# A change to a kernel

A Trainium2 kernel in raw Bass. Each change is traced through the code before it is run; then its result is given, and at the end why.

## The inputs

From the reference program:

~~~python
D_MODEL = 1024
BATCH = 1
SEQ = 128
DEPTH = 1
DEC_BATCH = 1
DEC_SEQ = 1024
PAST_LEN = 128
GRID_W = 64
MIX_W = D_MODEL
GLA_WIDTH = 512
GLA_HEADS = 4
GLA_DK = 64
GLA_DV = 128
GLA_LORA = 16
GLA_GATE_NORM = 16.0
GLA_CHUNK = 64
SWA_WIDTH = 512
SWA_HEAD_DIM = 64
SWA_HEADS = 8
SWA_KV_HEADS = 2
SWA_GROUP = 4
WINDOW = 128
ATTN_BLOCK = 128
ROPE_BASE = 10000.0
N_EXPERTS = 64
TOP_K = 8
N_EXPERT_GROUPS = 8
TOPK_GROUPS = 4
EXPERT_FF = 128
SHARED_FF = 256
ROUTED_SCALE = 2.5
EPS = 1e-6
IN_SIZES = (256, 256, 512, 512, 32, 512, 128, 128)
IN_COLS = 2336
kernel_name = "hybrid_gla_swa_moe_diffusion_step"
_drawn_inputs = setup_inputs
def setup_inputs(seed: int = 0) -> dict:
    key = jax.random.key(seed)
    ks = jax.random.split(key, 32)
    L, D = DEPTH, D_MODEL
    def nrm(k, shape, scale):
        return jax.random.normal(k, shape, jnp.float32) * scale
    return {
        "x_prompt": nrm(ks[0], (BATCH, SEQ, D), 1.0),
        "x_sample": nrm(ks[1], (DEC_BATCH, DEC_SEQ, D), 1.0),
        "c": nrm(ks[2], (DEC_BATCH, D), 1.0),
        "cache_swa_k": nrm(ks[3], (DEC_BATCH, L, PAST_LEN, SWA_KV_HEADS, SWA_HEAD_DIM), 1.0),
        "cache_swa_v": nrm(ks[4], (DEC_BATCH, L, PAST_LEN, SWA_KV_HEADS, SWA_HEAD_DIM), 1.0),
        "state_gla_fwd": nrm(ks[5], (DEC_BATCH, L, GLA_HEADS, GLA_DK, GLA_DV), 0.5),
        "state_gla_bwd": nrm(ks[6], (DEC_BATCH, L, GLA_HEADS, GLA_DK, GLA_DV), 0.5),
        "c_ctx": nrm(ks[7], (D,), 1.0),
        "w_ada": nrm(ks[8], (L, D, 6 * D), 0.5 * D ** -0.5),
        "b_ada": nrm(ks[9], (L, 6 * D), 0.02),
        "norm_attn_g": 1.0 + nrm(ks[10], (L, D), 0.05),
        "norm_ffn_g": 1.0 + nrm(ks[11], (L, D), 0.05),
        "w_in": nrm(ks[12], (L, D, IN_COLS), D ** -0.5),
        "gla_wa_f": nrm(ks[13], (L, GLA_LORA, GLA_HEADS * GLA_DK), GLA_LORA ** -0.5),
        "gla_ba_f": nrm(ks[14], (L, GLA_HEADS * GLA_DK), 0.1),
        "gla_wa_b": nrm(ks[15], (L, GLA_LORA, GLA_HEADS * GLA_DK), GLA_LORA ** -0.5),
        "gla_ba_b": nrm(ks[16], (L, GLA_HEADS * GLA_DK), 0.1),
        "gla_norm_g": 1.0 + nrm(ks[17], (L, GLA_DV), 0.05),
        "swa_sink": nrm(ks[18], (L, SWA_HEADS), 0.5),
        "w_out": nrm(ks[19], (L, MIX_W, D), MIX_W ** -0.5),
        "router_w": nrm(ks[20], (L, D, N_EXPERTS), D ** -0.5),
        "router_bias": nrm(ks[21], (L, N_EXPERTS), 0.01),
        "exp_w_gate": nrm(ks[22], (L, N_EXPERTS, D, EXPERT_FF), D ** -0.5),
        "exp_w_up": nrm(ks[23], (L, N_EXPERTS, D, EXPERT_FF), D ** -0.5),
        "exp_w_down": nrm(ks[24], (L, N_EXPERTS, EXPERT_FF, D), EXPERT_FF ** -0.5),
        "sh_w_gate": nrm(ks[25], (L, D, SHARED_FF), D ** -0.5),
        "sh_w_up": nrm(ks[26], (L, D, SHARED_FF), D ** -0.5),
        "sh_w_down": nrm(ks[27], (L, SHARED_FF, D), SHARED_FF ** -0.5),
        "final_norm_g": 1.0 + nrm(ks[28], (D,), 0.05),
    }
def setup_inputs(seed=0):
    import zlib
    import numpy as np
    out = dict(_drawn_inputs(seed))
    spreads = {}
    factors = {'state_gla_fwd': 8.0, 'state_gla_bwd': 8.0, 'gla_norm_g': 2.678, 'swa_sink': 8.0}
    for name, (base, spread) in spreads.items():
        noise = np.random.default_rng([zlib.crc32(name.encode()), seed]).standard_normal(out[name].shape)
        drawn = base * np.exp(spread * noise) if base else spread * noise
        out[name] = jnp.asarray(drawn.astype(out[name].dtype))
    for name, factor in factors.items():
        out[name] = (out[name] * factor).astype(out[name].dtype)
    return out
~~~

## The kernel

This version passes the check below. Parts that the changes do not touch are left out, as marked.

~~~python
from contextlib import ExitStack
import concourse.bass as bass
from concourse import mybir
F32 = mybir.dt.float32
BF16 = mybir.dt.bfloat16
I32 = mybir.dt.int32
ALU = mybir.AluOpType
ACT = mybir.ActivationFunctionType
AX = mybir.AxisListType
P = 128
D = 1024
KD = D // P
NT = 9
T = NT * P
EPS = 1e-6
HEADS = 4
DK, DV = 64, 128
FF = 128
FS = 256
NE = 64
# ... lines 21 to 23 left out
def cond_of(t):
    return 0 if t == 0 else 1
def project(nc, dram, keep):
    with ExitStack() as ctx:
        def sb(name, shape, dt=F32):
            return ctx.enter_context(nc.sbuf_tensor(name, shape, dt))
        def sem(name):
            return nc.alloc_semaphore(name)
# ... lines 32 to 47 left out
        NB = 3
# ... lines 49 to 56 left out
        ssq_done, std_done, rstd_done, xn_done = sem("ssq_done"), sem("std_done"), sem("rstd_done"), sem("xn_done")
        xT_done, hT_act, hT_dve = sem("xT_done"), sem("hT_act"), sem("hT_dve")
        proj_done, evac_act, evac_dve = sem("proj_done"), sem("evac_act"), sem("evac_dve")
        out_done = sem("kv_out_done")
# ... lines 61 to 65 left out
        def landed(eng, n):
            eng.wait_ge(ring_in[n % RING], 16 * (n // RING + 1))
        outs = []
        for kind, what in items:
# ... lines 70 to 99 left out
        block = ctx.enter_context(nc.Block())
        @block.sync
        def _(sp):
            for n, (kind, what) in enumerate(items):
                if n == 0:
                    sp.dma_start(vec[:], dram["vectors"]).then_inc(vec_in, 16)
                    sp.dma_start(keep["ident"][:], dram["ident"]).then_inc(ident_in, 16)
                if n >= RING:
                    used(sp, n - RING)
                c0, cn = (what * 512, 512) if kind == "ada" else what
                src = w_ada if kind == "ada" else w_in
                sp.dma_start(ring[n % RING][:, :, 0:cn], src[:, :, c0:c0 + cn]).then_inc(ring_in[n % RING], 16)
                if n == 1:
                    for t in range(NX):
                        sp.dma_start(xin[:, t, :], dram["x"](t)).then_inc(x_in[t], 16)
                if n == 4:
                    for t in range(NX, NT):
                        sp.wait_ge(xn_done, t - NX + 1)
                        sp.dma_start(xin[:, t % NX, :], dram["x"](t)).then_inc(x_in[t % NX], 16)
            kv0 = outs.index(("kv", 0, 0))
            sp.wait_ge(evac_act if by_act(kv0) else evac_dve, evacs_before(kv0 + 1, by_act(kv0)))
            sp.dma_start(dram["new_k"], keep["kv"][:, 0, 0:128]).then_inc(out_done, 16)
            sp.dma_start(dram["new_v"], keep["kv"][:, 0, 128:256]).then_inc(out_done, 16)
            sp.wait_ge(out_done, 32)
        @block.tensor
        def _(pe):
            pe.wait_ge(vec_in, 16)
            pe.wait_ge(ident_in, 16)
            pe.transpose(vecps, vec[:], keep["ident"][0:V_ROWS, 0:V_ROWS]).then_inc(vecT_done, 1)
# ... lines 129 to 144 left out
            def xT(t):
# ... lines 146 to 151 left out
                last.then_inc(xT_done, 1)
            TURNED_BEFORE = {0: range(5), 1: (5, 6), 2: (7, 8)}
            k = 0
            for n, (kind, what) in enumerate(items):
# ... lines 156 to 166 left out
                for kk in range(k, len(outs)):
                    if outs[kk][0] != kind:
                        break
                    _, m, t = outs[kk]
# ... lines 171 to 175 left out
                    if kk >= NB:
                        a = by_act(kk - NB)
                        pe.wait_ge(evac_act if a else evac_dve, evacs_before(kk - NB + 1, a))
# ... lines 179 to 193 left out
        def hT_half(act, t):
            act.wait_ge(xT_done, t + 1)
# ... lines 196 to 203 left out
        def _(act):
            act.wait_ge(vec_cols, 2)
            act.wait_ge(cond_zero, 1)
            act.activation(condT[:, :, 0:2].rearrange("p j k -> p k j"),
                           keep["vcol"][:, 0:16].rearrange("p (k j) -> p k j", k=2), ACT.Silu).then_inc(cond_done, 1)
            act.wait_ge(cond_done, 1)
            act.activation(keep["condT"][:], condT[:, :, 0:2], ACT.Copy)
            for t in range(NT):
                act.wait_ge(x_in[t % NX], 16 * (t // NX + 1))
                if t >= 1:
                    act.wait_ge(ssq_done, t)
                act.activation(junk[:], xin[:, t % NX, :], ACT.Square, accum_out=ssq[:, t:t + 1]).then_inc(ssq_done, 1)
                act.wait_ge(ssq_done, t + 1)
                act.activation(std[:, t:t + 1], ssq[:, t:t + 1], ACT.Sqrt, scale=1.0 / D,
                               bias=keep["eps"][:]).then_inc(std_done, 1)
                if t >= 2:
                    hT_half(act, t - 2)
            hT_half(act, NT - 2)
            hT_half(act, NT - 1)
            for k, (kind, m, t) in enumerate(outs):
                if by_act(k):
                    act.wait_ge(proj_done, k + 1)
                    act.activation(dest(kind, m, t), source(kind, k), ACT.Silu if kind == "gg" else ACT.Copy,
                                   scale=scale_of(kind, m)).then_inc(evac_act, 1)
        @block.vector
        def _(dve):
# ... lines 230 to 236 left out
            def norm(t):
                dve.wait_ge(std_done, t + 1)
                dve.reciprocal(rstd[:, t:t + 1], std[:, t:t + 1]).then_inc(rstd_done, 1)
                dve.wait_ge(rstd_done, t + 1)
                if t >= 2:
                    dve.wait_ge(xT_done, t - 1)
                dve.tensor_scalar(xn[:, t % 2, :], xin[:, t % NX, :], rstd[:, t:t + 1], None, ALU.mult).then_inc(xn_done, 1)
            def hT_low(t):
                dve.wait_ge(xT_done, t + 1)
# ... lines 246 to 262 left out
            dve.tensor_tensor(keep["mod"][:, 0:16, :], modps[:, 0:16, :],
                              bada[:, 0:16].unsqueeze(2).to_broadcast([P, 16, 2]), ALU.add).then_inc(mod_cols, 1)
# ... lines 265 to 279 left out
def linear_attention(nc, dram, keep):
    with ExitStack() as ctx:
        def sb(name, shape, dt=F32):
            return ctx.enter_context(nc.sbuf_tensor(name, shape, dt))
        def ps(name, shape):
            return ctx.enter_context(nc.psum_tensor(name, shape, F32))
        def sem(name):
            return nc.alloc_semaphore(name)
# ... lines 288 to 312 left out
        S = sb("S", [P, 4, NT, P])
# ... lines 314 to 340 left out
        block = ctx.enter_context(nc.Block())
        @block.sync
        def _(sp):
            sp.wait_ge(zeroed, 1)
            for strip in range(4):
                sp.dma_start(wab[32 * strip:32 * strip + 16, 0:256], dram["gla_wa_f"]).then_inc(const_in, 16)
                sp.dma_start(wab[32 * strip + 16:32 * strip + 32, 256:512], dram["gla_wa_b"]).then_inc(const_in, 16)
            sp.dma_start(mask[:], dram["gla_mask"]).then_inc(const_in, 16)
            sp.dma_start(normg[:], dram["gla_norm_g"].to_broadcast([P, P])).then_inc(const_in, 16)
            sp.dma_start(S0[:, 0:2, :], dram["state_f"].rearrange("(m p) v -> p m v", p=P)).then_inc(const_in, 16)
            sp.dma_start(S0[:, 2:4, :], dram["state_b"].rearrange("(m p) v -> p m v", p=P)).then_inc(const_in, 16)
            sp.wait_ge(s_done, 4)
            sp.dma_start(dram["new_f"].rearrange("(m p) v -> p m v", p=P), S[:, 0:2, 0, :]).then_inc(state_out, 16)
            sp.dma_start(dram["new_b"].rearrange("(m p) v -> p m v", p=P), S[:, 2:4, 0, :]).then_inc(state_out, 16)
            sp.wait_ge(state_out, 32)
        @block.tensor
        def _(pe):
# ... lines 358 to 436 left out
            for n, t in enumerate(range(1, NT)):
# ... lines 438 to 440 left out
                for half in range(2):
                    for d in range(2):
                        m = 2 * d + half
                        edge = t == (1, NT - 1)[d]
                        for h in range(2):
                            rows = slice(DK * h, DK * h + DK)
# ... lines 447 to 451 left out
        def _(act):
# ... lines 453 to 509 left out
        def _(pool):
# ... lines 511 to 533 left out
            for t in range(NT):
                g3 = keep["gg"][:, t, :].rearrange("p (h v) -> p h v", h=HEADS)
                pool.tensor_tensor(g3, g3, normg[:].unsqueeze(1).to_broadcast([P, HEADS, DV]), ALU.mult).then_inc(gate_done, 1)
        @block.vector
        def _(dve):
# ... lines 539 to 550 left out
            def cumulate(u):
# ... lines 552 to 564 left out
                else:
# ... lines 566 to 568 left out
                    dve.tensor_tensor(c3, c3, tot.to_broadcast([P, G, P]), ALU.add).then_inc(cum_done, 1)
                    dve.wait_ge(cum_done, u + 1)
                for f, size in ((FKD, 8), (F64, 64), (F32L, 32), (F16, 16)):
                    n = 2 * size
                    cv = c.rearrange("p (n b) -> p n b", b=n)
                    at = size - 1 if m < 2 else size
                    last = dve.tensor_tensor(fac[b][:, f, :].rearrange("p (n b) -> p n b", b=n), cv,
                                             cv[:, :, at:at + 1].to_broadcast([P, W // n, n]), ALU.subtract)
                at = P - 1 if m < 2 else 0
# ... lines 578 to 644 left out
def window_attention(nc, dram, keep):
    with ExitStack() as ctx:
        def sb(name, shape, dt=F32):
            return ctx.enter_context(nc.sbuf_tensor(name, shape, dt))
        def ps(name, shape):
            return ctx.enter_context(nc.psum_tensor(name, shape, F32))
        def sem(name):
            return nc.alloc_semaphore(name)
        NH, HD = 8, 64
# ... lines 654 to 676 left out
        zero = sb("zero_row", [P, D])
        zeroed, sums_zero = sem("zero_made"), sem("sums_zero")
# ... lines 679 to 698 left out
        def width(t):
            return P * sum(n for _, _, n in windows(t))
        def values(slot, g):
            cols = slice(P + g * HD, P + g * HD + HD)
            if slot == 0:
                return cv[:, g * HD:(g + 1) * HD]
            return keep["kv"][:, slot % 9, cols]
        block = ctx.enter_context(nc.Block())
        @block.sync
        def _(sp):
            sp.dma_start(ck[:], dram["cache_k"]).then_inc(const_in, 16)
            sp.dma_start(cv[:], dram["cache_v"]).then_inc(const_in, 16)
            sp.dma_start(rope[:], dram["rope"]).then_inc(const_in, 16)
            sp.dma_start(bias[:], dram["band"]).then_inc(const_in, 16)
            sp.dma_start(sink[:], dram["sink"].to_broadcast([P, NH])).then_inc(const_in, 16)
            for i in range(ITEMS):
                if i >= RING:
                    sp.wait_ge(ada_done, i - RING + 1)
                c0 = FIRST * P + i * 512
# ... lines 718 to 727 stand in the diff
            pool.wait_ge(const_in, 80)
            for n, t in enumerate(range(1, NT)):
                if n >= 2:
                    pool.wait_ge(qT_done, n)
                    pool.wait_ge(kT_done, n + 1)
                r = rq[n % 2]
                for src, dst, heads in ((keep["qs"][:, t, :], slice(0, 512), 8), (keep["kv"][:, t, 0:128], slice(512, 640), 2)):
                    cos = rope[:, t - 1, 0, :].unsqueeze(1).to_broadcast([P, heads, HD])
                    o3 = r[:, dst].rearrange("p (h d) -> p h d", d=HD)
                    pool.tensor_tensor(o3, src.rearrange("p (h d) -> p h d", d=HD), cos, ALU.mult)
                    x4 = src.rearrange("p (h a b d) -> p h a b d", a=2, b=2, d=16)
                    t4 = rt[:, dst].rearrange("p (h a b d) -> p h a b d", a=2, b=2, d=16)
                    s4 = rope[:, t - 1, 1, :].rearrange("p (a b d) -> p a b d", a=2, b=2)
                    for b in range(2):
                        last = pool.tensor_tensor(t4[:, :, :, b, :], x4[:, :, :, 1 - b, :],
                                                  s4[:, :, b, :].unsqueeze(1).to_broadcast([P, heads, 2, 16]), ALU.mult)
                last.then_inc(rope_step, 1)
                pool.wait_ge(rope_step, n + 1)
                pool.tensor_tensor(r[:], r[:], rt[:], ALU.add).then_inc(rope_done, 1)
                pool.wait_ge(rope_done, n + 1)
        @block.tensor
        def _(pe):
            turned = [0]
            def turn_k(slot):
                if turned[0]:
                    pe.wait_ge(kT_kept, turned[0])
                src = {0: ck[:], 9: keep["kv"][:, 0, 0:P]}.get(slot)
                if src is None:
                    pe.wait_ge(rope_done, slot)
                    src = rq[(slot - 1) % 2][:, 512:640]
                pe.transpose(ps_k[:, 0:P], src, keep["ident"][:]).then_inc(kT_done, 1)
                turned[0] += 1
            def turn_q(t):
# ... lines 761 to 766 left out
                for r in range(4):
                    last = pe.transpose(ps_q[:, r * P:(r + 1) * P], src[:, r * P:(r + 1) * P], keep["ident"][:])
                last.then_inc(qT_done, 1)
            def scores(m):
# ... lines 771 to 775 left out
                for c, slot, tiles in windows(t):
                    for g in range(2):
                        rows = slice(HD * g, HD * g + HD)
                        last = pe.matmul(ps_s[g][:, c:c + tiles * P], qT[t % NQ][rows, r, :],
                                         kT[rows, slot * P:(slot + tiles) * P], start=True, stop=True)
                last.then_inc(s_done, 1)
            def turn_p(n):
# ... lines 783 to 786 left out
                for c in range(0, width(t), P):
                    last = pe.transpose(ps_p[n % 2][:, c:c + P], sc[n % NP_][:, c:c + P], keep["ident"][:])
                last.then_inc(pT_done, 1)
            def output(n):
# ... lines 791 to 794 left out
                slots = [s + i for _, s, n_ in windows(t) for i in range(n_)]
                for i, slot in enumerate(slots):
                    last = pe.matmul(ps_o[t % 2][:, h * HD:(h + 1) * HD], prT[n % 4][:, i * P:(i + 1) * P],
                                     values(slot, h // 4), start=(i == 0), stop=(i == len(slots) - 1))
# ... lines 799 to 845 left out
        def _(act):
# ... lines 847 to 851 left out
            def keep_k(i, slot):
                act.wait_ge(kT_done, i + 1)
                act.activation(kT[:, slot * P:(slot + 1) * P], ps_k[:, 0:P], ACT.Copy).then_inc(kT_kept, 1)
# ... lines 855 to 891 left out
        def _(dve):
# ... lines 893 to 920 left out
            def finish(t):
# ... lines 922 to 925 left out
                dve.tensor_tensor(keep["qs"][:, t, :].rearrange("p (h d) -> p h d", d=HD),
                                  ps_o[t % 2][:].rearrange("p (h d) -> p h d", d=HD),
                                  rden[:, t, :].unsqueeze(2).to_broadcast([P, NH, HD]), ALU.mult).then_inc(att_done, 1)
# ... lines 929 to 947 left out
HALF = P // 2
NBMAX = 104
TAB = NBMAX + 4
SUM_ROWS = T + P
NOWHERE = 1 << 20
def out_and_route(nc, dram, keep):
    with ExitStack() as ctx:
        def sb(name, shape, dt=F32):
            return ctx.enter_context(nc.sbuf_tensor(name, shape, dt))
        def ps(name, shape):
            return ctx.enter_context(nc.psum_tensor(name, shape, F32))
        def sem(name):
            return nc.alloc_semaphore(name)
# ... lines 961 to 966 left out
        rows = sb("rows", [P, 3, 2, D])
# ... lines 968 to 972 left out
        before = sb("before", [P, GE * GE])
# ... lines 974 to 1001 left out
        slot = rof[:, 1024:1024 + NT * NE].rearrange("p (t e) -> p t e", e=NE)
# ... lines 1003 to 1019 left out
        ps_r = ps("ps_r4", [P, 512])
# ... lines 1021 to 1028 left out
        dve_step, gx_done, ssq_done, ln_done, rstd_done = sem("dve_step4"), sem("gx_done"), sem("ssq2_done"), sem("ln2_done"), sem("rstd2_done")
# ... lines 1030 to 1033 left out
        down_done, t_done, x_done = sem("down6"), sem("t6_done"), sem("x6_done")
# ... lines 1035 to 1041 left out
        block = ctx.enter_context(nc.Block())
        @block.sync
        def _(sp):
            sp.dma_start(wo[:], dram["w_out"].rearrange("(j p) n -> p j n", p=P)).then_inc(w_in, 16)
            sp.dma_start(rw[:], dram["router_w"].rearrange("(p j) n -> p j n", j=KD)).then_inc(w_in, 16)
            for t in range(NT):
                sp.dma_start(keep["x1"][:, t, :], dram["x"](t)).then_inc(x_in[t], 16)
            sp.dma_start(rb[:], dram["router_bias"].to_broadcast([P, NE])).then_inc(const_in, 16)
            sp.dma_start(before[:], dram["before"].to_broadcast([P, GE * GE])).then_inc(const_in, 16)
            sp.dma_start(upperf[:], dram["upper"]).then_inc(const_in, 16)
            sp.dma_start(iota[:], dram["iota"].to_broadcast([P, P])).then_inc(const_in, 16)
            sp.dma_start(rcol[:], dram["route_cols"]).then_inc(const_in, 16)
            for t in range(NT):
                sp.wait_ge(h2_done, t + 1)
                sp.dma_start(dram["h2"][t * P:(t + 1) * P, :], h2[t % 2][:]).then_inc(h2_out[t % 2], 16)
                if t == NT - 3:
                    sp.wait_ge(mixT_done, NT)
                    sp.dma_start(wgu[:, 0, :], dram["sh_w_gate"].rearrange("(p j) f -> p (j f)", j=KD)).then_inc(wgu_in, 16)
                    sp.dma_start(wgu[:, 1, :], dram["sh_w_up"].rearrange("(p j) f -> p (j f)", j=KD)).then_inc(wgu_in, 16)
                    sp.dma_start(wd, dram["sh_w_down"].rearrange("(k p) n -> p k n", p=P)).then_inc(wd_in, 16)
            sp.wait_ge(h2_out[0], 16 * 5)
            sp.wait_ge(h2_out[1], 16 * 4)
        @block.tensor
        def _(pe):
# ... lines 1066 to 1200 left out
        def _(act):
# ... lines 1202 to 1207 left out
            def square(t):
                act.wait_ge(x1_done, t + 1)
                act.activation(h2[t % 2][:], keep["x1"][:, t, :], ACT.Square, accum_out=ssq[:, t:t + 1]).then_inc(ssq_done, 1)
                act.wait_ge(ssq_done, t + 1)
                act.activation(lnm[:, t:t + 1], ssq[:, t:t + 1], ACT.Ln, scale=1.0 / D, bias=keep["eps"][:]).then_inc(ln_done, 1)
                act.wait_ge(ln_done, t + 1)
                act.activation(rstd[:, t:t + 1], lnm[:, t:t + 1], ACT.Exp, scale=-0.5).then_inc(rstd_done, 1)
# ... lines 1215 to 1218 left out
            def logit_exp(t):
                act.wait_ge(r_done, t + 1)
                act.activation(gate[:, t, :], ps_r[:, 0:NE], ACT.Exp, scale=-1.0).then_inc(exp_done, 1)
# ... lines 1222 to 1253 left out
        def _(pool):
            for t in range(NT):
                pool.wait_ge(sc_done, t + 1)
                pool.tensor_tensor(h2[t % 2][:], h2[t % 2][:], rows[:, 2, cond_of(t), :], ALU.add).then_inc(h2_done, 1)
# ... lines 1258 to 1265 left out
            def add_shared(t):
                pool.wait_ge(t_done, t + 1)
                pool.tensor_tensor(keep["x1"][:, t, :], keep["x1"][:, t, :], t6[t % 2], ALU.add).then_inc(x_done, 1)
# ... lines 1269 to 1281 left out
        def _(dve):
# ... lines 1283 to 1300 left out
            def residual(t):
# ... lines 1302 to 1306 left out
                dve.tensor_tensor(h2[t % 2][:], ps_o[:].rearrange("p n k -> p (n k)"), rows[:, 0, c, :], ALU.mult).then_inc(gx_done, 1)
# ... lines 1308 to 1310 left out
            def scale(t):
                dve.wait_ge(rstd_done, t + 1)
                dve.scalar_tensor_tensor(out=h2[t % 2][:], in0=keep["x1"][:, t, :], scalar=rstd[:, t:t + 1],
                                         in1=rows[:, 1, cond_of(t), :], op0=ALU.mult, op1=ALU.mult).then_inc(sc_done, 1)
# ... lines 1315 to 1318 left out
            def pick(t):
# ... lines 1320 to 1342 left out
                mask = gm[:].unsqueeze(2).to_broadcast([P, GE, GE])
# ... lines 1344 to 1357 left out
                step(dve.tensor_tensor(eq[:], sel[:].unsqueeze(1).to_broadcast([P, TOPK, NE]),
                                       best[:].unsqueeze(2).to_broadcast([P, TOPK, NE]), ALU.is_equal))
                step(dve.tensor_tensor(eq[:], eq[:], e.unsqueeze(1).to_broadcast([P, TOPK, NE]), ALU.mult))
# ... lines 1361 to 1366 left out
            def keep_shared(t):
                dve.wait_ge(down_done, t + 1)
                if t >= 2:
                    dve.wait_ge(x_done, t - 1)
                dve.tensor_tensor(t6[t % 2], ps_o[:].rearrange("p n k -> p (n k)"), keep["g2"][:, cond_of(t), :], ALU.mult).then_inc(t_done, 1)
            def slots():
                dve.wait_ge(rank_done, 1)
                step(dve.tensor_scalar(nbi, ps_n[1][:, NE:2 * NE], float(HALF - 1), None, ALU.add))
# ... lines 1375 to 1379 left out
                step(dve.tensor_scalar(start, start, float(HALF), 1.0, ALU.mult, ALU.add))
                dve.tensor_tensor(slot[:, 0:8, :], ps_n[0].rearrange("p (t e) -> p t e", e=NE),
                                  start.unsqueeze(1).to_broadcast([P, 8, NE]), ALU.add)
                step(dve.tensor_tensor(slot[:, 8, :], ps_n[1][:, 0:NE], start, ALU.add))
                step(dve.tensor_tensor(slot, slot, M[:], ALU.mult))
                for t in range(NT):
                    last = dve.max(s8[:, t, :], slot[:, t, :])
# ... lines 1387 to 1393 left out
            def places(t):
                if t >= 2:
                    dve.wait_ge(tab_done, t - 1)
                dve.tensor_tensor(entry[t % 2][:, :, 0, :], iota[:, 0:TAB].unsqueeze(1).to_broadcast([P, TOPK, TAB]),
                                  b8[:, t, :].unsqueeze(2).to_broadcast([P, TOPK, TAB]), ALU.is_equal)
                dve.tensor_tensor(place[t % 2], iota[:].unsqueeze(1).to_broadcast([P, TOPK, P]),
                                  r8[:, t, :].unsqueeze(2).to_broadcast([P, TOPK, P]), ALU.is_equal).then_inc(place_done, 1)
# ... lines 1401 to 1417 left out
            def write_table():
                tab = keep["tab"]
                dve.wait_ge(tab_done, NT)
                token = ps_tab[:, 0, :]
                dve.tensor_copy(tab[:, :, 2].bitcast(F32), ps_tab[:, 1, :])
                step(dve.tensor_scalar(empty, token, 0.0, float(NOWHERE), ALU.is_equal, ALU.mult))
                step(dve.scalar_tensor_tensor(out=tab[:, :, 0], in0=empty, scalar=-1.0, in1=token, op0=ALU.add, op1=ALU.add))
                step(dve.tensor_scalar(empty, token, 0.0, spare, ALU.is_equal, ALU.mult))
                step(dve.scalar_tensor_tensor(out=tab[:, :, 1], in0=empty, scalar=shift, in1=token, op0=ALU.add, op1=ALU.add))
            mix_half(0)
            for t in range(NT):
                if t + 1 < NT:
                    mix_half(t + 1)
                residual(t)
                scale(t)
                if t >= 1:
                    h_half(t - 1)
# ... lines 1435 to 1463 left out
def experts(nc, dram, keep):
    with ExitStack() as ctx:
        def sb(name, shape, dt=F32):
            return ctx.enter_context(nc.sbuf_tensor(name, shape, dt))
        def ps(name, shape):
            return ctx.enter_context(nc.psum_tensor(name, shape, F32))
        def sem(name):
            return nc.alloc_semaphore(name)
        NW = 8
        AHEAD = 4
        FOURS = NBMAX // 4
        w = sb("w_exp", [P, NW * 3, D])
        buf = keep["mix"]
        x = [buf[:, i * D:(i + 1) * D] for i in range(4)]
# ... lines 1478 to 1484 stand in the diff
        own_gu = [sb(f"own_gu{i}", [P, 2, D]) for i in range(2)]
        own_d = sb("own_d", [P, D])
        ps_x = ps("ps_x5", [P, D])
        ps_g = [ps(f"ps_g5_{i}", [P, 512]) for i in range(2)]
        ps_h = ps("ps_h5", [P, 512])
        ps_y = ps("ps_y5", [P, D])
# ... lines 1491 to 1496 stand in the diff
        xT_done, xT_act, xT_dve = sem("xT5_done"), sem("xT5_act"), sem("xT5_dve")
        gu_done, silu_done, h_done, hT_done, hT_kept = sem("gu_done"), sem("silu_done"), sem("h_done"), sem("hT_done"), sem("hT_kept")
        down_done, y_act, y_dve = sem("down_done"), sem("y_act"), sem("y_dve")
        own_gu_done, own_d_done = sem("own_gu_done"), sem("own_d_done")
        wg = dram["exp_w_gate"].rearrange("(e p j) f -> e p (j f)", p=P, j=KD)
# ... lines 1502 to 1513 left out
        def expert_of(eng, b, half):
            return eng.value_load(keep["bexp"][0:1, bass.ds(b * 2 + half, 1)], min_val=0, max_val=NE - 1)
        block = ctx.enter_context(nc.Block())
        @block.sync
        def _(sp):
            def issue(e, slot):
                for k, src in enumerate((wg, wu, wd)):
                    sp.dma_start(w[:, 3 * slot + k, :], src[e, :, :]).then_inc(w_in[slot], 16)
            def ready(o, i):
                sp.wait_ge(w_in[i], (o + 1) * 48)
                sp.sem_inc(w_ready, 1)
            def replace(o, i, wait=True):
                if wait:
                    last = sp.value_load(keep["bend"][0:1, bass.ds(o * NW + (i - 1), 1)], min_val=0, max_val=NBMAX)
# ... lines 1528 to 1550 left out
        @block.gpsimd
        def _(pool):
            def gather(k, b):
                pool.tensor_copy(gi[k][:], keep["tab"][:, b, 0:1]).then_inc(gi_done, 1)
                pool.wait_ge(gi_done, b + 1)
                pool.sem_inc(passed, 1)
# ... lines 1557 to 1581 stand in the diff
                pool.wait_ge(x_in[k], before + 32)
        @block.tensor
        def _(pe):
            def turn_x(k, b, n):
                pe.wait_ge(x_in[k], n * 16 + 16)
                for j in range(KD):
                    last = pe.transpose(ps_x[:, j * P:(j + 1) * P], x[k][:, j:D:KD], keep["ident"][:])
                last.then_inc(xT_done, 1)
            def down(par, b, slot):
                pe.wait_ge(hT_kept, b + 1)
                pe.wait_ge(own_d_done, b + 1)
                for n in range(2):
                    cols = slice(n * 512, (n + 1) * 512)
                    pe.matmul(ps_y[0:HALF, cols], hT[par][:, 0:HALF], w[:, slot * 3 + 2, cols], start=True, stop=True)
                    last = pe.matmul(ps_y[HALF:P, cols], hT[par][:, HALF:P], own_d[:, cols], start=True, stop=True)
                last.then_inc(down_done, 1)
            def turn_h(par, b):
                pe.wait_ge(h_done, b + 1)
                pe.transpose(ps_h[:, 0:P], h[par][:], keep["ident"][:]).then_inc(hT_done, 1)
            turn_x(0, 0, 0)
            def body(i):
                former = None if first(i) else expert_of(pe, i * 4 - 1, 0)
                for k in range(4):
                    b, par = i * 4 + k, k % 2
                    e = expert_of(pe, b, 0)
                    slot = e % NW
# ... lines 1608 to 1615 left out
                    for j in range(KD):
                        ff = slice(j * FF, (j + 1) * FF)
                        pe.matmul(ps_g[par][0:HALF, 0:2 * FF].rearrange("p (k f) -> p k f", k=2),
                                  xT[par][:, j * P:j * P + HALF], w[:, bass.ds(slot * 3, 2), ff],
                                  start=(j == 0), stop=(j == KD - 1))
                        last = pe.matmul(ps_g[par][HALF:P, 0:2 * FF].rearrange("p (k f) -> p k f", k=2),
                                         xT[par][:, j * P + HALF:(j + 1) * P], own_gu[par][:, :, ff],
# ... lines 1623 to 1631 left out
            last, _ = fours(pe, body)
            slot = expert_of(pe, last, 0) % NW
# ... lines 1634 to 1636 left out
            down(1, last, slot)
        def move_x(eng, copy, done, half, par, b, wait):
            eng.wait_ge(xT_done, b + 1)
            if wait:
                eng.wait_ge(gu_done, b - 1)
            copy(xT[par][:, half * 512:(half + 1) * 512], ps_x[:, half * 512:(half + 1) * 512]).then_inc(done, 1)
        def move_y(eng, copy, done, half, k, b, n):
            eng.wait_ge(down_done, b + 1)
            if n is not None:
                eng.wait_ge(y_out[k], n)
            copy(y[k][:, half * 512:(half + 1) * 512], ps_y[:, half * 512:(half + 1) * 512]).then_inc(done, 1)
# ... lines 1648 to 1651 left out
        @block.scalar
        def _(act):
# ... lines 1654 to 1682 left out
        @block.vector
        def _(dve):
            move_x(dve, dve.tensor_copy, xT_dve, 1, 0, 0, False)
            def own_gate_up(par, b, wait):
                e = expert_of(dve, b, 1)
                dve.wait_ge(w_ready, e + 1)
                if wait:
                    dve.wait_ge(gu_done, b - 1)
                dve.tensor_copy(own_gu[par][:], w[:, bass.ds((e % NW) * 3, 2), :]).then_inc(own_gu_done, 1)
            own_gate_up(0, 0, False)
            def body(i):
                for k in range(4):
                    b, par = i * 4 + k, k % 2
                    own_gate_up(1 - par, b + 1, not (first(i) and k == 0))
                    dve.wait_ge(silu_done, b + 1)
                    if not (first(i) and k < 2):
                        dve.wait_ge(hT_done, b - 1)
                    dve.scalar_tensor_tensor(out=h[par][:], in0=s[par][:], scalar=keep["tab"][:, b, 2:3].bitcast(F32),
                                             in1=ps_g[par][:, FF:2 * FF], op0=ALU.mult, op1=ALU.mult).then_inc(h_done, 1)
                    move_x(dve, dve.tensor_copy, xT_dve, 1, 1 - par, b + 1, not (first(i) and k == 0))
                    if not (first(i) and k == 0):
                        move_y(dve, dve.tensor_copy, y_dve, 1, (k + 3) % 4, b - 1, stores_before(i, k))
            last, before = fours(dve, body)
            move_y(dve, dve.tensor_copy, y_dve, 1, 3, last, before)
def combine(nc, dram, keep):
    with ExitStack() as ctx:
        def sb(name, shape, dt=F32):
# ... lines 1710 to 1719 stand in the diff
        junk = sb("junk7", [P, D])
# ... lines 1721 to 1764 stand in the diff
                dve.wait_ge(std_done, t + 1)
                if t == 0:
                    dve.wait_ge(fg_in, 16)
                dve.reciprocal(rstd[:, t:t + 1], std[:, t:t + 1]).then_inc(rstd_done, 1)
                dve.wait_ge(rstd_done, t + 1)
                if t >= 2:
                    dve.wait_ge(stored[t % 2], 16 * (t // 2))
                dve.scalar_tensor_tensor(out=out[t % 2][:], in0=keep["x1"][:, t, :], scalar=rstd[:, t:t + 1], in1=fg[:],
                                         op0=ALU.mult, op1=ALU.mult).then_inc(out_done, 1)
# ... lines 1774 to 1778 left out
        @block.scalar
        def _(act):
            nc.scalar.preload_act_table_set("sqrt_and_others")
            for t in range(NT + 1):
                if t < NT:
                    act.wait_ge(x_done, t + 1)
                    if t >= 1:
                        act.wait_ge(ssq_done, t)
                    act.activation(junk[:], keep["x1"][:, t, :], ACT.Square, accum_out=ssq[:, t:t + 1]).then_inc(ssq_done, 1)
                    act.wait_ge(ssq_done, t + 1)
                    act.activation(std[:, t:t + 1], ssq[:, t:t + 1], ACT.Sqrt, scale=1.0 / D, bias=keep["eps"][:]).then_inc(std_done, 1)
                if t >= 1:
                    act.wait_ge(out_done, t)
                    act.dma_start(dram["y_out"](t - 1), out[(t - 1) % 2][:]).then_inc(stored[(t - 1) % 2], 16)
            act.wait_ge(stored[0], 16 * 5)
            act.wait_ge(stored[1], 16 * 4)
def program(nc, dram):
    with ExitStack() as ctx:
        def sb(name, shape, dt=F32):
            return ctx.enter_context(nc.sbuf_tensor(name, shape, dt))
        keep = {
            "ident": sb("ident", [P, P]),
            "eps": sb("eps", [P, 1]),
            "vcol": sb("vcol", [P, V_ROWS]),
            "mod": sb("mod", [P, 48, 2]),
            "condT": sb("condT", [P, KD, 2]),
# ... lines 1805 to 1811 stand in the diff
        with ExitStack() as mixer:
            def sb(name, shape, dt=F32):
                return mixer.enter_context(nc.sbuf_tensor(name, shape, dt))
            keep["mix"] = sb("mix", [P, 2 * NT * 512])
            keep["gg"] = keep["mix"][:, 0:NT * 512].rearrange("p (t n) -> p t n", n=512)
            keep["qs"] = keep["mix"][:, NT * 512:].rearrange("p (t n) -> p t n", n=512)
            with ExitStack() as inner:
                def sb(name, shape, dt=F32):
                    return inner.enter_context(nc.sbuf_tensor(name, shape, dt))
                keep["vg"] = sb("vg", [P, NT, 512])
                keep["kv"] = sb("kv", [P, NT, 256])
                keep["qkT"] = sb("qkT", [P, 4, T])
                keep["loraT"] = sb("loraT", [P, T])
# ... lines 1825 to 1827 left out
            with ExitStack() as late:
                def sb(name, shape, dt=F32):
                    return late.enter_context(nc.sbuf_tensor(name, shape, dt))
                keep["tab"] = sb("tab", [P, TAB, 4], I32)
                keep["bexp"] = sb("bexp", [1, 2 * P], I32)
                keep["bend"] = sb("bend", [1, NE + 2], I32)
                keep["g2"] = sb("g2_rows", [P, 2, D])
                keep["x1"] = sb("x1", [P, NT, D])
                with nc.sbuf_tensor("h2T", [P, KD, T], F32) as h2T:
# ... lines 1837 to 1840 left out
def rope_table():
# ... lines 1842 to 1846 left out
    for half, at in enumerate((pos // grid_w, pos % grid_w)):
        ang = at.astype(np.float32)[:, None] * inv_freq[None, :]
        table[:, 0, half, :, :] = np.cos(ang)[:, None, :]
        table[:, 1, half, 0, :] = -np.sin(ang)
        table[:, 1, half, 1, :] = np.sin(ang)
    return np.ascontiguousarray(table.reshape(8, P, 2, 64).transpose(1, 0, 2, 3))
def route_columns():
# ... lines 1854 to 1860 stand in the diff
    t, s = np.arange(P)[:, None], np.arange(P)[None, :]
    band = np.zeros((P, 896), np.float32)
    band[:, P:2 * P] = np.where(s >= t, 0.0, -1e30)
    band[:, 3 * P:4 * P] = band[:, 6 * P:] = np.where(s <= t, 0.0, -1e30)
    return band
def kernel(**inputs):
# ... lines 1867 to 1870 left out
    rows = [a["c_ctx"].reshape(8, P), a["c"].reshape(8, P), a["norm_attn_g"].reshape(8, P), a["norm_ffn_g"].reshape(8, P),
            a["b_ada"].reshape(48, P), a["gla_ba_f"].reshape(2, P), a["gla_ba_b"].reshape(2, P)]
    host = {
        "vectors": np.concatenate(rows),
        "ident": np.eye(P, dtype=np.float32),
# ... lines 1876 to 1893 left out
    dram = {n: nc.dram_tensor("in_" + n, x.shape, mybir.dt.from_np(x.dtype), kind="ExternalInput").ap() for n, x in host.items()}
    dram["x"] = lambda t: dram["xp"] if t == 0 else dram["xs"][(t - 1) * P:t * P, :]
    for n, s in outs:
        dram[n] = nc.dram_tensor("out_" + n, s, F32, kind="ExternalOutput").ap()
    dram["y_out"] = lambda t: dram["yp"] if t == 0 else dram["ys"][(t - 1) * P:t * P, :]
# ... lines 1899 to 1901 left out
    return tuple(r["out_" + n].reshape(s) for (n, _), s in zip(outs, shapes))
~~~

## The check

Each version is built for the chip and then run in the instruction-level simulator with its race detector on. The run must end, and the outputs must be finite and agree with the reference within bounds. A version can fail by a data race, a semaphore race, a deadlock, NaN or inf, wrong values, a read of memory that it has not written, or a refusal by the build. The simulator fills memory that was never written with NaN and refuses most reads of bytes that still belong to an earlier tile. The race detector takes semaphore waits and drains, with what follows from them, as order. Queue order serves between TensorE's matmuls and transposes, except in the row-tile case below; on another engine it does not order a compute instruction's write after an earlier compute instruction's read, whatever the distance. It also counts as data races, when nothing orders them, two engines on one PSUM bank and 32-partition quadrant, reads included; two matmuls from different row tiles of one tiling mode into one bank and quadrant; and two Pool instructions in which different Q7 cores both read or both write the same 16 partitions, the cores being counted from each operand's start partition. A wait on an engine's compute instruction covers its earlier compute instructions. Most reads of SBUF or PSUM bytes last written under another tensor's name are refused, padding included.

## Change 1, to the kernel above

~~~diff
--- before.py
+++ after.py
@@ -718,10 +718,10 @@
                 sp.dma_start(ring[i % RING][:], dram["w_ada"].rearrange("(j p) n -> p j n", p=P)[:, :, c0:c0 + 512]).then_inc(ring_in[i % RING], 16)
                 if i == 0:
                     sp.wait_ge(zeroed, 1)
-                if 4 * i < 2 * SUM_ROWS // P:
-                    rows = dram["y"].rearrange("(p t) n -> p t n", p=P)[:, 4 * i:4 * i + 4, :]
-                    sp.dma_start(rows, zero[:].unsqueeze(1).to_broadcast([P, 4, D])).then_inc(sums_zero, 16)
-            sp.wait_ge(sums_zero, 80)
+                if 5 * i < SUM_ROWS // P:
+                    rows = dram["y"].rearrange("(p t) n -> p t n", p=P)[:, 5 * i:5 * i + 5, :]
+                    sp.dma_start(rows, zero[:].unsqueeze(1).to_broadcast([P, 5, D])).then_inc(sums_zero, 16)
+            sp.wait_ge(sums_zero, 32)
         @block.gpsimd
         def _(pool):
             pool.memset(zero[:], 0.0).then_inc(zeroed, 1)
@@ -1478,7 +1478,7 @@
         xT = [buf[:, (4 + i) * D:(5 + i) * D] for i in range(2)]
         y = [buf[:, (6 + i) * D:(7 + i) * D] for i in range(3)] + [sb("y5_3", [P, D])[:]]
         gi = [sb(f"gather_row{i}", [P, 1], I32) for i in range(4)]
-        si = [sb(f"scatter_row{i}", [P, 1], I32) for i in range(4)]
+        si = [[sb(f"scatter_row{h}{i}", [HALF, 1], I32) for i in range(4)] for h in range(2)]
         s = [sb(f"silu{i}", [P, FF]) for i in range(2)]
         h = [sb(f"hid{i}", [P, FF]) for i in range(2)]
         hT = [sb(f"hidT{i}", [P, P]) for i in range(2)]
@@ -1491,6 +1491,7 @@
         w_in = [sem(f"w_in{i}") for i in range(NW)]
         w_ready = sem("w_ready")
         x_in = [sem(f"x5_in{i}") for i in range(4)]
+        y_low = [sem(f"y_low{i}") for i in range(4)]
         y_out = [sem(f"y_out{i}") for i in range(4)]
         passed = sem("pool_passed")
         gi_done, si_done = sem("gi_done"), sem("si_done")
@@ -1557,25 +1558,32 @@
                 pool.indirect_dma_start(out=x[k], out_offset=None, in_=dram["h2"],
                                         in_offset=bass.IndirectOffsetOnAxis(ap=gi[k][:], axis=0),
                                         bounds_check=T - 1, oob_is_err=False).then_inc(x_in[k], 16)
+            def scatter(k, half, landed):
+                pool.indirect_dma_start(out=dram["y"], out_offset=bass.IndirectOffsetOnAxis(ap=si[half][k][:], axis=0),
+                                        in_=y[k][half * HALF:(half + 1) * HALF, :], in_offset=None,
+                                        bounds_check=SUM_ROWS - 1, compute_op=ALU.add).then_inc(landed, 16)
             for k in range(4):
                 gather(k, k)
             def body(i):
                 for k in range(4):
                     b = i * 4 + k
-                    pool.wait_ge(xT_done, b + 1)
-                    pool.sem_inc(passed, 1)
-                    gather(k, b + 4)
                     if not (first(i) and k == 0):
                         pool.wait_ge(y_out[(k + 3) % 4], (i + (k > 0)) * 16)
                         pool.sem_inc(passed, 1)
-                    pool.tensor_copy(si[k][:], keep["tab"][:, b, 1:2]).then_inc(si_done, 1)
+                    for half in range(2):
+                        last = pool.tensor_copy(si[half][k][:], keep["tab"][half * HALF:(half + 1) * HALF, b, 1:2])
+                    last.then_inc(si_done, 1)
                     pool.wait_ge(si_done, b + 1)
                     pool.wait_ge(y_act, b + 1)
                     pool.wait_ge(y_dve, b + 1)
                     pool.sem_inc(passed, 1)
-                    pool.indirect_dma_start(out=dram["y"], out_offset=bass.IndirectOffsetOnAxis(ap=si[k][:], axis=0),
-                                            in_=y[k], in_offset=None,
-                                            bounds_check=2 * SUM_ROWS - 1, compute_op=ALU.add).then_inc(y_out[k], 16)
+                    scatter(k, 0, y_low[k])
+                    pool.wait_ge(xT_done, b + 1)
+                    pool.sem_inc(passed, 1)
+                    gather(k, b + 4)
+                    pool.wait_ge(y_low[k], (i + 1) * 16)
+                    pool.sem_inc(passed, 1)
+                    scatter(k, 1, y_out[k])
             last, before = fours(pool, body)
             for k in range(4):
                 pool.wait_ge(y_out[k], before + 16)
@@ -1710,10 +1718,7 @@
             return ctx.enter_context(nc.sbuf_tensor(name, shape, dt))
         def sem(name):
             return nc.alloc_semaphore(name)
-        H = D // 2
-        NS = 2
-        NB = NT
-        sums = sb("sums7", [P, NB, NS, D])
+        sums = sb("sums7", [P, NT, D])
         r = [sb(f"r7_{i}", [P, D]) for i in range(2)]
         out = [sb(f"out7_{i}", [P, D]) for i in range(2)]
         fg = sb("fg", [P, D])
@@ -1721,44 +1726,22 @@
         ssq = sb("ssq7", [P, NT])
         std = sb("std7", [P, NT])
         rstd = sb("rstd7", [P, NT])
-        ps_r = [ctx.enter_context(nc.psum_tensor(f"ps_r7_{i}", [P, 512], F32)) for i in range(2)]
-        sum_in, fg_in = [sem(f"sum_in{t}") for t in range(NB)], sem("fg_in")
-        low_done, high_done, g_done, x_done, ssq_done, std_done, rstd_done, out_done = (
-            sem("low7_done"), sem("high7_done"), sem("g7_done"), sem("x7_done"), sem("ssq7_done"), sem("std7_done"), sem("rstd7_done"), sem("out7_done"))
-        low_read = sem("low7_read")
+        sum_in, fg_in = [sem(f"sum_in{t}") for t in range(NT)], sem("fg_in")
+        g_done, x_done, ssq_done, std_done, rstd_done, out_done = (
+            sem("g7_done"), sem("x7_done"), sem("ssq7_done"), sem("std7_done"), sem("rstd7_done"), sem("out7_done"))
         stored = [sem(f"stored{i}") for i in range(2)]
         block = ctx.enter_context(nc.Block())
         @block.sync
         def _(sp):
             for t in range(NT):
-                for i in range(NS):
-                    at = SUM_ROWS * i + t * P
-                    sp.dma_start(sums[:, t, i, :], dram["y"][at:at + P, :]).then_inc(sum_in[t], 16)
+                sp.dma_start(sums[:, t, :], dram["y"][t * P:(t + 1) * P, :]).then_inc(sum_in[t], 16)
                 if t == 1:
                     sp.dma_start(fg[:], dram["final_g"].to_broadcast([P, D])).then_inc(fg_in, 16)
-        @block.tensor
-        def _(pe):
-            for t in range(NT):
-                pe.wait_ge(sum_in[t], 16 * NS)
-                if t >= 2:
-                    pe.wait_ge(low_read, t - 1)
-                for i in range(NS):
-                    last = pe.matmul(ps_r[t % 2][:], keep["ident"][:], sums[:, t, i, 0:H], start=(i == 0), stop=(i == NS - 1))
-                last.then_inc(low_done, 1)
-        @block.gpsimd
-        def _(pool):
-            for t in range(NT):
-                s = sums[:, t, :, H:D]
-                pool.wait_ge(sum_in[t], 16 * NS)
-                pool.tensor_tensor(s[:, 0, :], s[:, 0, :], s[:, 1, :], ALU.add).then_inc(high_done, 1)
         @block.vector
         def _(dve):
             def total(t):
-                g2 = keep["g2"][:, cond_of(t), :]
-                dve.wait_ge(low_done, t + 1)
-                dve.tensor_tensor(r[t % 2][:, 0:H], ps_r[t % 2][:], g2[:, 0:H], ALU.mult).then_inc(low_read, 1)
-                dve.wait_ge(high_done, t + 1)
-                dve.tensor_tensor(r[t % 2][:, H:D], sums[:, t, 0, H:D], g2[:, H:D], ALU.mult).then_inc(g_done, 1)
+                dve.wait_ge(sum_in[t], 16)
+                dve.tensor_tensor(r[t % 2][:], sums[:, t, :], keep["g2"][:, cond_of(t), :], ALU.mult).then_inc(g_done, 1)
                 dve.wait_ge(g_done, t + 1)
                 dve.tensor_tensor(keep["x1"][:, t, :], keep["x1"][:, t, :], r[t % 2][:], ALU.add).then_inc(x_done, 1)
             def norm(t):
@@ -1805,7 +1788,7 @@
             "fold": sb("fold", [P, 2]),
         }
         dram["h2"] = nc.dram_tensor("h2_rows", (T, D), F32, kind="Internal").ap()
-        dram["y"] = nc.dram_tensor("sum_rows", (2 * SUM_ROWS, D), F32, kind="Internal").ap()
+        dram["y"] = nc.dram_tensor("sum_rows", (SUM_ROWS, D), F32, kind="Internal").ap()
         def stage(build):
             with nc.cleanup_on_exit():
                 build(nc, dram, keep)
@@ -1854,7 +1837,7 @@
     import numpy as np
     slot = np.arange(P)
     cols = [t * P + slot + 1 for t in range(NT)]
-    cols += [T + slot % HALF + 1, SUM_ROWS * (slot // HALF) - 1, 2 * slot, 2 * slot + 1]
+    cols += [T + slot % HALF + 1, slot * 0 - 1, 2 * slot, 2 * slot + 1]
     return np.stack(cols, 1).astype(np.float32)
 def band_table():
     import numpy as np
~~~

### Trace

1. The hunks in order.
- Window stage: `dram["y"]` is zeroed in slices of 5 row groups, with a final `sums_zero` wait of 32 instead of 80.
- Experts: `si` becomes two lists of four `[HALF, 1]` tiles.
- Experts: four `y_low` semaphores are added.
- Pool body: one 128-row scatter becomes two 64-row scatters, and `gather(k, b + 4)` moves between them.
- Combine: `sums` becomes `[P, NT, D]`. The PE and Pool blocks, `ps_r`, `low_done`, `high_done` and `low_read` are removed. DVE multiplies the loaded rows directly.
- Program: `dram["y"]` shrinks to `(SUM_ROWS, D)`.
- `route_columns`: the shift column becomes -1 everywhere.

2. Zeroing. SUM_ROWS = 1152 + 128 = 1280, and 1280 // 128 = 10. The rearrange gives `[128, 10, 1024]`. `5 * i < 10` holds for i = 0 and i = 1, giving slices 0:5 and 5:10, which cover everything. Both sides are `[P, 5, D]`. Two DMAs add 32, which equals the wait. The old count was 4i < 20, so five DMAs and 80, which agrees with the old constant. The i = 0 DMA still follows `sp.wait_ge(zeroed, 1)`. No row is left unwritten before the accumulate.

3. Row numbers. `write_table` puts `empty + shift + token` in column 1, with `empty` equal to `spare` where the token is 0. A token value is t*128 + slot + 1, so the row is 0 to 1151. An empty slot gets (T + slot % 64 + 1) - 1 = 1152 to 1215. `bounds_check=SUM_ROWS - 1` is 1279, so everything is in range. `slot * 0 - 1` keeps shape `[128]` for the stack.

4. Could one DMA name a row twice? The Trainium skill, on DMA, says that a repeated destination index in one accumulating scatter lands only one addend. A block's partitions 0 to 63 serve one expert and 64 to 127 possibly another, as `expert_of(..., b, 0)` and `(..., b, 1)` show. A token meets an expert once, and the spare rows are slot % 64, unique inside a half. Across halves row 1152 occurs twice, and a real token can too, but those are now separate DMAs.

5. Are those DMAs ordered? The same skill page requires the earlier accumulate's semaphore before another touches the same bytes.
- Block 0: the low scatter raises `y_low[0]` to 16. Pool waits for (0+1)*16 = 16 and then issues the high scatter on `y_out[0]`.
- Block 1: Pool waits for `y_out[0]` >= (0+1)*16 before its low scatter.
- Block 4 (i = 1, k = 0): it waits for `y_out[3]` >= 16, which is block 3's high scatter. Its own low scatter raises `y_low[0]` to 32, against a wait of 32.
- Last block: `y_low` is waited in the body and `y_out` by the closing loop at `before + 16`.

Every successive pair is separated by a full completion.

6. `y[k]` reuse. `move_y` waits only for `y_out[k]`. Does this also cover the low half's DMA read? The high scatter is issued after the `y_low[k]` wait, so its completion follows the low one. There is still one `y_out` increment per block, so the `stores_before` counts stay valid. Both scatters follow the `y_act` and `y_dve` waits, so the rows at 64 to 127 are ready as well.

7. Index tiles. `si[0][k]` and `si[1][k]` are each written over all 64 rows before use. `then_inc` sits on the second copy, and that wait covers the first. `si_done` rises by one per block, matching b + 1. For reuse at b + 4, the low tile's reader ended at `y_low` and the high tile's at the next block's `y_out` wait. The column read, `1:2`, is int32 in and out.

8. The high copy reads partitions 64 to 127 and writes 0 to 63. Is this a race between Q7 cores? Counted from the operand starts, cores 0 to 3 read 64-127, while the gather copy of the full `tab` reads those partitions with cores 4 to 7. That would be a conflict if the two were unordered. Before the si copies, the previous gather ended its copy with `pool.wait_ge(gi_done, ...)`; for block 0 it was the initial gather. After them, `pool.wait_ge(si_done, b + 1)` precedes the next gather copy. Between the two si copies, the reads cover different partitions, and both writes use cores 0 to 3 on 0-63. SBUF access with start 64 and 64 rows keeps to quadrant boundaries, and no PSUM operand is present. The conflict is excluded by those two waits.

9. The moved gather and a possible cycle. At block b, Pool has issued gathers up to b + 3. It then waits for `y_act` and `y_dve` of b. DVE's `move_y` for b runs in body b + 1, after `move_x` of b + 2, which needs x of b + 2. That gather is already issued: for b = 0, gathers 0 to 3 are out and x of block 2 is needed. PE's full body is left out, but nothing printed asks for block b + 4 before y of b. `gather(k, b + 4)` still follows `xT_done >= b + 1`, which protects both `x[k]` and `gi[k]`. At b = 0 the gather waits for `gi_done` 5, having made 4 + 1 increments. The largest table index is 103 + 4 = 107 < TAB = 108. The closing `x_in` count remains `before + 32`.

10. `passed` gains an increment per block. No printed line waits on it, and the omitted SP lines cannot be inspected.

11. Combine. Each `sum_in[t]` gets one DMA, 16, against `wait_ge(sum_in[t], 16)`. Rows t*128 to (t+1)*128 reach 1152. Operands are `[P, 1024]` SBUF tensors from partition 0. The removed blocks took away the `low_done` and `high_done` waits, which guarded only PSUM and the high-half sum. `r[t % 2]` is rewritten at t = 2 after its reader at t = 0. `total(1)` waits for `g_done` 2, whose instruction comes after the t = 0 add, so that read is covered. At t = 8, `g_done` 8 waited in `total(7)` does the same. `x_done` still feeds ACT, and `fg_in` is still waited in `norm(0)`.

12. Space and names. Four small tiles become eight, while `sums` halves from 72 KiB to 36 KiB per partition. The names `scatter_row00` to `scatter_row13` are distinct, and the comprehension's `h` does not reach the later list `h`. No remaining printed line uses `H`, `NS`, `NB` or `ps_r` in combine.

13. The riskiest new access is the second accumulate into rows the first may share; `pool.wait_ge(y_low[k], (i + 1) * 16)` closes it, and the `y_out` wait closes the next block's. The shifted-partition Pool copy is closed by the `gi_done` and `si_done` waits. Residual doubt lies in the unseen users of `passed` and in the builder's treatment of 64-row indirect scatters. The forecast is a pass.

Verdict before the run: it passes the check (chance of passing: 84 in 100).

### Result

The version failed with a data race.

~~~text
RaceCondition: Serialization hazard (Pool instruction with Q7 core 4 reading SBUF partitions 64-79 then Pool instruction with Q7 core 0 reading SBUF partitions 64-79): the earlier instruction completes at semaphore $109 >= 16 and engine Pool has only waited for $109 >= 0 when the current instruction issues; two Q7 cores both reading, or both writing, the same 16 SBUF partitions at the same time can corrupt data and hang the Pool engine (seen on trn2 hardware). Make the Pool engine wait for the earlier instruction's completion before it issues the current one.
Earlier instruction:
I-7534 :  PL DMACopy out=[dt.float32@mix_set:[[9216, 128], [1, 1024]]] in=[dt.float32@h2_rows_set:[[1024, 1152], [1, 1024]], dt.int32@gather_row0_set:[[1, 128], [1, 1]], R[Pool_val_1151_7532]] queue=qPoolDynamic mode=Copy oob_is_err=False cce_op=AluOpType.bypass single_packet=False ant_dge_precooked=False  update:S[x5_in0]+=16
Current instruction:
I-7563 :  PL TensorCopy out=[dt.int32@scatter_row10_set:[[1, 64], [1, 1]]] in=[dt.int32@tab_set+27649:[[432, 64], [1, 1]]]  update:S[si_done]++1
~~~

## Trying a fix

The earlier line is block 0's gather DMA: its 128-row index `gather_row0` is read with core 4 on partitions 64-79, and it completes at `x5_in0` >= 16 ($109). The current line is the changed high-half copy into `scatter_row10`. `tab_set+27649` is 64 * 432 + 1, column 1 from partition 64, so core 0 reads 64-79. The `gi_done` wait covers only the copy before the DMA; Pool waits for `x_in` only at the end. Step 8 missed this reader. A repair must order the copy after every gather in flight or remove the partition shift from Pool. `write_table` leaves column 3 unused in the printed code. Letting DVE place the high rows there once, on partitions 0 to 63, costs no space and keeps gathers in flight. No other printed Pool compute operand starts at 64.

~~~diff
--- before.py
+++ after.py
@@ -1425,4 +1425,5 @@
                 step(dve.tensor_scalar(empty, token, 0.0, spare, ALU.is_equal, ALU.mult))
                 step(dve.scalar_tensor_tensor(out=tab[:, :, 1], in0=empty, scalar=shift, in1=token, op0=ALU.add, op1=ALU.add))
+                step(dve.tensor_copy(tab[0:HALF, :, 3], tab[HALF:P, :, 1]))
             mix_half(0)
             for t in range(NT):
@@ -1572,5 +1573,5 @@
                         pool.sem_inc(passed, 1)
                     for half in range(2):
-                        last = pool.tensor_copy(si[half][k][:], keep["tab"][half * HALF:(half + 1) * HALF, b, 1:2])
+                        last = pool.tensor_copy(si[half][k][:], keep["tab"][0:HALF, b, 1 + 2 * half:2 + 2 * half])
                     last.then_inc(si_done, 1)
                     pool.wait_ge(si_done, b + 1)
~~~

Both index copies and both scatter indices now start at partition 0, so cores 0 to 3 meet only partitions 0 to 63, as in the gathers. The DVE copy follows a `step` and moves row numbers below 2^24 exactly. No tile is added. The extra `step` likely only raises a running count. The remaining risk is the high scatter's data source, `y[k]` from partition 64, if the detector assigns it to Q7 cores too. A pass is likelier. Chance of passing: 77 in 100.

The patched version passed the check.

The run confirms that with the shifted Pool read gone the check passes; the patched version was not run on a chip. The patch cures the fault: the 64-row scatters and their order stay, and gathers stay in flight. It gives up only column 3 of `tab`, plus one DVE `step`, which no run tested alone. That the `step` only raises a running count was a guess at left-out lines.

## Why change 1 failed

The check counts two unordered Pool instructions in which different Q7 cores read the same 16 partitions as a data race, and it counts the cores from each operand's start partition. An indirect DMA on the Pool queue is such an instruction through its offset tile. Before the change the index copy covered all 128 rows from partition 0, so each core stayed on its own partitions, whatever gathers were in flight. By the message, the hazard is real on trn2 hardware too, where it can corrupt data and hang the Pool engine.

The trace in hindsight. Step 8 raised the right hazard and then closed it wrongly. Of what `gather` issues, it compared the shifted copy only with the `tensor_copy`, for which "`pool.wait_ge(gi_done, ...)`" is enough. It left out the `pool.indirect_dma_start(` that `gather` issues after that wait, with `gi[k][:]` as an operand.

The printed code showed the gap: at block 0 the `y_out` wait is skipped, and the `y_act` wait comes after the index copies. In change 1, later blocks would make the same shifted copy; the failed run stopped at block 0 and did not reach them.

Step 13 repeated the false closure, "closed by the `gi_done` and `si_done` waits". Steps 2, 3 and 5 hold, and so does the single load per `sum_in[t]` in step 11. The doubt in step 13 about 64-row indirect scatters did not come true: the patched version keeps both and passes.

To carry over. When the start partition of a Pool compute operand changes, compare its core-to-partition map with every Pool instruction still in flight, indirect DMAs and their offset tiles included. Where different cores would both read or both write the same 16 partitions, ask for a wait that covers the earlier instruction's own completion (for a DMA, its completion semaphore and not only the copy that fed it), or choose a start partition that keeps each core on the same partitions.
